# Two-layer hybrid of gated recurrence, banded and top-k attention with modulation

A Trainium2 kernel in raw Bass, and a series of changes to it. Each change is traced through the code, then its result is given.

Each of the `DEPTH` layers normalises and modulates the activations in `xy`, projects them by `w_in`, runs a gated recurrence and eight attention heads, and projects back by `w_out`. Weights stream through four ring slots: SP loads a chunk into `raw`, the scalar engine copies it to `w_hi`, GPSIMD writes the remainder to `w_lo`, and the tensor engine sums the three high and low products in `proj[0]` or `proj[1]`. The scalar and vector engines empty those banks and do the rotations, softmax, selection and recurrence. Counting semaphores order the engines: `raw_in`, `hi_ready`, `lo_ready` and `chunks_used` carry a chunk round the ring, and `bank_free` returns a `proj` bank. Some semaphores get a start count that SP adds first, and `hold` adds the same number to the threshold.

## The inputs

The reference program's inputs, by name, type and shape:

~~~text
x_prompt: float32 [1, 512, 2048]
x_sample: float32 [1, 64, 2048]
c_prompt: float32 [1, 2048]
c_sample: float32 [1, 2048]
state_conv: float32 [2, 1, 3, 1024]
state_lru: float32 [2, 1, 1024]
cache_band_k: float32 [2, 1, 256, 4, 128]
cache_band_v: float32 [2, 1, 256, 4, 128]
cache_dsa_k: float32 [2, 1, 256, 4, 128]
cache_dsa_v: float32 [2, 1, 256, 4, 128]
cache_dsa_idx_k: float32 [2, 1, 256, 64]
g_norm: float32 [2, 2048]
w_ada: float32 [2, 2048, 6144]
b_ada: float32 [2, 6144]
w_in: float32 [2, 2048, 7248]
conv_w: float32 [2, 4, 1024]
conv_b: float32 [2, 1024]
w_rg: float32 [2, 8, 128, 128]
b_rg: float32 [2, 1024]
w_ig: float32 [2, 8, 128, 128]
b_ig: float32 [2, 1024]
lru_lambda: float32 [2, 1024]
rel_bias: float32 [2, 4, 513]
g_branch: float32 [2, 2048]
w_out: float32 [2, 2048, 2048]
g_final: float32 [2048]
~~~

## The kernel

This version passes the check below. Parts that the changes do not touch are left out, as marked.

~~~python
from contextlib import ExitStack
import concourse.bass as bass
import numpy as np
from concourse import mybir
F32 = mybir.dt.float32
F32R = mybir.dt.float32r
BF16 = mybir.dt.bfloat16
ALU = mybir.AluOpType
ACT = mybir.ActivationFunctionType
AX = mybir.AxisListType
P = 128
D_MODEL, SEQ, DEC, PAST, DEPTH = 2048, 512, 64, 256, 2
KT = D_MODEL // P
T = SEQ + DEC
HALF = T // 2
D_LRU, HEADS, HD = 1024, 4, 128
G = D_LRU // P
IDX_HEADS, IDX_DIM, TOPK, TOPK_S = 16, 64, 128, 80
CHUNK, CONV_W, EPS, NEG, TAKEN = 64, 4, 1e-6, -1e30, -3e38
REL = 256
D_IN = 7248
SCALE = float(HD) ** -0.5
IDX_SCALE = float(IDX_DIM) ** -0.5 * float(IDX_HEADS) ** -0.5
ROPE_THETA = 500000.0
KI = 0
QI = 1
LRU = QI + 8
HEAD = LRU + 2 * G
OUT = HEAD + 8 * 4
TILES = OUT + KT
RING = 4
KC = 4
CHUNKS = TILES * 4
USES = ((TILES + 1) // 2, TILES // 2)
COL_KI = 7168
COLS = {"qi": 6144, "xa": 0, "za": 1024}
ADA = 3 * KT
NEW_K = SEQ + PAST
KEYS = NEW_K + DEC
NS = PAST + DEC
W = SEQ + 3 + DEC + 1
S0 = SEQ + 3
WH = W // 2
ACC = {1: 0, 2: 256, 3: 640, 4: 1152}
SEL = {0: 0, 1: 128, 2: 384, 3: 768, 4: 1280}
NK = {0: 128, 1: 256, 2: 384, 3: 512, 4: NS}
NQ = {0: P, 1: P, 2: P, 3: P, 4: DEC}
# ... lines 48 to 50 left out
def head_col(h, part):
    return 2048 + (h // HEADS) * 2048 + part * 512 + (h % HEADS) * P
def build(nc, inp, out, scratch):
    with ExitStack() as ctx:
        def sb(name, shape, dt=F32):
            return ctx.enter_context(nc.sbuf_tensor(name, shape, dt))
        started = []
        start = {}
        def sem(name, at=0):
            start[name] = at
            s = ctx.enter_context(nc.semaphore(name))
            if at:
                started.append((s, at))
            return s
        xy = sb("xy", [P, KT, T])
        act_hi = sb("act_hi", [P, KT, T], F32R)
        act_lo = sb("act_lo", [P, KT, T], F32R)
        raw = sb("raw", [P, RING, KC, P])
        w_hi = sb("w_hi", [P, RING, KC, P], F32R)
        w_lo = sb("w_lo", [P, RING, KC, P], F32R)
# ... lines 71 to 103 left out
        def cut(n):
            nonlocal at
            at += n
            return work[:, at - n:at]
# ... lines 108 to 118 left out
        k_tok = cut(5 * P).rearrange("p (b n) -> p b n", b=5)
        lb = [work[:, first + n * 584:first + (n + 1) * 584] for n in range(2)] \
            + [lbf[:, n * 584:(n + 1) * 584] for n in range(3)] \
            + [work[:, first + 2 * 584:first + 3 * 584]]
        vrow = lb[4][:, 0:2 * P].rearrange("p (a n) -> p a n", a=2)
        d_rot = lb[3]
        ada_w = work[:, :].rearrange("p (s k n) -> p s k n", s=4, k=KT)
        x_row = work[:, :].rearrange("p (s n) -> p s n", s=4)
        x_old = [work[:, n * T:(n + 1) * T] for n in range(4)]
        y_row = [work[:, 2048 + 2048 * j:4096 + 2048 * j] for j in range(2)]
        h_f = [lb[0][:, 0:T], lb[1][:, 0:T]]
        r_x = lb[2][:, 0:T]
        r_b = [lb[2 + j][:, 0:T] for j in range(3)]
        z_t = qi_raw
        proj = [ctx.enter_context(nc.psum_tensor(f"proj{b}", [P, 2, 512], F32)) for b in range(2)]
        misc = ctx.enter_context(nc.psum_tensor("misc", [P, 4, 512], F32))
# ... lines 135 to 144 left out
        c_ready = sem("c_ready")
        vec_in = sem("vec_in")
        vec_made = sem("vec_made")
        vec_ready = sem("vec_ready")
        ada_in = [sem(f"ada_in{s}") for s in range(4)]
        ada_used = sem("ada_used")
        mod_ready = sem("mod_ready")
        ss_made = sem("ss_made")
        ms_ready = sem("ms_ready")
        r_ready = sem("r_ready")
        norm_x = sem("norm_x")
        pad_ready = sem("pad_ready")
        h_split = sem("h_split")
        h_ready = sem("h_ready")
        raw_in = [sem(f"raw_in{s}") for s in range(RING)]
        hi_ready = sem("hi_ready")
        lo_ready = sem("lo_ready", RING)
        chunks_used = sem("chunks_used", RING)
        bank_free = [sem(f"bank_free{b}", 1) for b in range(2)]
        evac = sem("evac")
        swapped = sem("swapped")
        roped = sem("roped")
        rope_in = sem("rope_in")
        ci_in = sem("ci_in")
        ki_ready = sem("ki_ready")
        s_made = sem("s_made")
        s_read = sem("s_read", 1)
        idx_made = sem("idx_made", 1)
        idx_read = sem("idx_read", 1)
        relu_made = sem("relu_made")
        relu_used = sem("relu_used", 1)
        sel_ready = sem("sel_ready")
        t_made = sem("t_made", 1)
        t_read = sem("t_read", 1)
        exp_made = sem("exp_made")
        y_neg = sem("y_neg", 1)
        p_ready = sem("p_ready")
        o_made = sem("o_made", 1)
        o_read_a = sem("o_read_a", 1)
        o_read_v = sem("o_read_v", 1)
        zs_ready = sem("zs_ready", 1)
        gate_w_in = sem("gate_w_in")
        conv_ready = sem("conv_ready", 1)
        gates_made = sem("gates_made", 1)
        gates_read = sem("gates_read", 1)
        root_made = sem("root_made")
        hs_ready = sem("hs_ready", 1)
        hs_sq = sem("hs_sq")
        sq_made = sem("sq_made")
        sq_used = sem("sq_used", 1)
        bias_in = sem("bias_in")
        bias_ready = sem("bias_ready")
        ck_in = sem("ck_in")
        cv_in = sem("cv_in")
        ki_out = sem("ki_out", 16)
        tok_out = sem("tok_out", 16)
        sqc_ready = sem("sqc_ready")
        stat_ready = sem("stat_ready")
        stat_out = sem("stat_out", 16)
        old_in = [sem(f"old_in{s}") for s in range(4)]
        rel_rows = sem("rel_rows")
        rel_out = sem("rel_out")
        lam_exp = sem("lam_exp")
        x_new = sem("x_new")
        yn_made = sem("yn_made")
        yt_made = sem("yt_made")
        yt_read = sem("yt_read")
        y_out = [sem(f"y_out{s}") for s in range(2)]
        ticks = sem("ticks")
        def hold(eng, s, value):
            eng.wait_ge(s, value + start[s.name])
            eng.sem_inc(ticks, 1)
        def chunk_no(l, t, c):
            return l * CHUNKS + t * 4 + c
        def tile_made(eng, l, t):
            hold(eng, chunks_used, chunk_no(l, t, 4))
        block = ctx.enter_context(nc.Block())
        def wide(ps, n=HALF):
            return ps[:, :, 0:n]
        def halves(ap):
            return ap.rearrange("p (a n) -> p a n", a=2)
        def q_cols(b):
            return slice(b * P, b * P + NQ[b])
        def key_cols(b):
            return slice(0, NK[b]) if b < 4 else slice(SEQ, KEYS)
        PARTS = ((0, SEQ, 0), (SEQ, T, 1))
        T_EV = 3 + 8 * 8
        SQ_U = 32
        TOK = 32 * 16
        CONSTS = 9
        @block.sync
        def _(sp):
            for s, n in started:
                sp.sem_inc(s, n)
            for dst, src in (
                (ident[:, :], inp["ident"]), (swap_i[:, :], inp["swap_i"]), (swap_d[:, :], inp["swap_d"]),
                (selm[:, 0:P], inp["causal"]), (ones[:, :], inp["ones"]),
                (vrow[0:16, 0, :], inp["c_prompt"].rearrange("a (r p) -> (a r) p", p=P)),
                (vrow[16:32, 0, :], inp["c_sample"].rearrange("a (r p) -> (a r) p", p=P)),
                (vrow[32:48, 0, :], inp["g_final"].rearrange("(r p) -> r p", p=P)),
                (lbf[0:8, 0:384], inp["rel_bias"].rearrange("l h n -> (l h) n")[:, 129:513]),
            ):
                sp.dma_start(dst, src).then_inc(const_in, 16)
# ... lines 248 to 257 left out
            sp.wait_ge(rel_out, 32)
            sp.dma_start(scratch["windows"][:, 0:CHUNK, 0:CHUNK], inp["blocked"]).then_inc(rel_out, 16)
            sp.wait_ge(x_whole, 1)
            sp.dma_start(scratch["x_keep"][0], xy[:, :, :]).then_inc(x_kept, 16)
            sp.wait_ge(rel_out, 48)
            with sp.Fori(0, DEPTH) as l:
# ... lines 264 to 273 left out
                    src = {1: lambda a: a.rearrange("(r p) -> r p", p=P),
                           2: lambda a: a.rearrange("a (r p) -> (a r) p", p=P),
                           3: lambda a: a.rearrange("a b (r p) -> (a b r) p", p=P)}[len(src.shape)](src)
                    sp.dma_start(vrow[row:row + rows, int(n > 6), :], src).then_inc(vec_in, 16)
                hold(sp, tok_out, l * TOK)
                w_ada = inp["w_ada"][l].rearrange("(k p) n -> p k n", p=P)
                for s in range(4):
                    sp.dma_start(ada_w[:, s], w_ada[:, :, s * P:(s + 1) * P]).then_inc(ada_in[s], 16)
                with sp.Fori(1, ADA // 4) as j:
                    for s in range(4):
                        hold(sp, ada_used, l * ADA + j * 4 + (s - 3))
                        sp.dma_start(ada_w[:, s], w_ada[:, :, bass.ds(j * 512 + s * P, P)])\
                            .then_inc(ada_in[s], 16)
                sp.dma_start(rope[:, :, :], inp["rope_i"]).then_inc(rope_in, 16)
                sp.dma_start(ci[:, :, :], inp["cache_dsa_idx_k"][l, 0].rearrange("(b p) n -> p b n", p=P))\
                    .then_inc(ci_in, 16)
                w_in = inp["w_in"][l].rearrange("(k p) n -> p k n", p=P)
                w_out = inp["w_out"][l].rearrange("(k p) n -> p k n", p=P)
                def load(w, t, col, width=P):
                    for c in range(4):
                        hold(sp, lo_ready, chunk_no(l, t, c) + 1 - RING)
                        sp.dma_start(raw[:, c, :, 0:width],
                                     w[:, c * KC:(c + 1) * KC, bass.ds(col, width)]).then_inc(raw_in[c], 16)
                load(w_in, KI, COL_KI, 80)
                with sp.Fori(0, 8) as q:
                    load(w_in, QI + q, COLS["qi"] + q * P)
                with sp.Fori(0, G) as g:
                    load(w_in, LRU + 2 * g, COLS["xa"] + g * P)
                    hold(sp, gates_made, l * G + g)
                    sp.dma_start(w_rg[:, :], inp["w_rg"][l, g]).then_inc(gate_w_in, 16)
                    sp.dma_start(w_ig[:, :], inp["w_ig"][l, g]).then_inc(gate_w_in, 16)
                    load(w_in, LRU + 1 + 2 * g, COLS["za"] + g * P)
                def load_head_extras(h, values):
# ... lines 307 to 316 left out
                for h in range(8):
# ... lines 318 to 320 left out
                    if h == HEADS - 1:
                        sp.dma_start(rope[0:32, :, :], inp["rope_d"]).then_inc(rope_in, 16)
                    load(w_in, HEAD + 4 * h + 1, head_col(h, 1))
                    load(w_in, HEAD + 4 * h + 2, head_col(h, 2))
# ... lines 325 to 341 left out
                sp.wait_ge(yt_read, 4 * (b + 1))
                n = P if b < 4 else DEC
                dst = out["y_prompt"][0, b * P:(b + 1) * P, :] if b < 4 else out["y_sample"][0]
                sp.dma_start(dst, y_row[b % 2][0:n, :]).then_inc(y_out[b % 2], 16)
            sp.wait_ge(y_out[0], 48)
            sp.wait_ge(y_out[1], 32)
            hold(sp, tok_out, DEPTH * TOK)
            hold(sp, ki_out, DEPTH * 32)
            hold(sp, stat_out, DEPTH * 64)
            sp.wait_ge(x_kept, 16 + DEPTH * KT * 16)
        @block.gpsimd
        def _(pool):
            def split(l, t, width=P):
                for c in range(4):
                    pool.wait_ge(hi_ready, chunk_no(l, t, c) + 1)
                    pool.tensor_tensor(w_lo[:, c, :, 0:width], raw[:, c, :, 0:width],
                                       w_hi[:, c, :, 0:width].bitcast(F32), ALU.subtract)\
                        .then_inc(lo_ready, 1)
            with pool.Fori(0, DEPTH) as l:
                split(l, KI, 80)
                with pool.Fori(1, TILES) as t:
                    split(l, t)
        @block.tensor
        def _(pe):
            pe.wait_ge(const_in, CONSTS * 16)
            pe.transpose(proj[0][:, 0, 0:48], vrow[0:48, 0, :], ident[0:48, 0:48]).then_inc(vec_made, 1)
            for b in range(5):
                n = P if b < 4 else DEC
                pe.wait_ge(x_in[b % 4], 16 * (b // 4 + 1))
                for k4 in range(4):
                    e = 4 * b + k4
# ... lines 373 to 379 left out
            def sum_squares(ps, src):
                for half in range(2):
                    m = pe.matmul(ps[:, half, 0:HALF], ones[:, :], src[:, half * HALF:(half + 1) * HALF],
                                  start=True, stop=True)
                m.then_inc(ss_made, 1)
            with pe.Fori(0, DEPTH) as l:
                hold(pe, vec_in, (l + 1) * 160)
                hold(pe, x_whole, l + 1)
                pe.transpose(t_ps[:, 0:P], vrow[:, 0, :], ident[:, :])
                pe.transpose(o_ps[:, 0:48], vrow[0:48, 1, :], ident[0:48, 0:48]).then_inc(vec_made, 1)
                hold(pe, bank_free[0], l * USES[0])
                sum_squares(proj[0], sqx)
                pe.wait_ge(c_ready, 1)
                with pe.Fori(0, ADA // 4) as j:
                    for s in range(4):
                        hold(pe, ada_in[s], (l * (ADA // 4) + j + 1) * 16)
                        for k in range(KT):
                            m = pe.matmul(s_ps[0][:, bass.ds(j * 8 + 2 * s, 2)], ada_w[:, s, k, :],
                                          sc[:, k, :], start=(k == 0), stop=(k == KT - 1))
                        m.then_inc(ada_used, 1)
                def chunks(t, b, use, cs, width=P, acts=None):
                    for c in cs:
                        if c == 0:
                            pe.wait_ge(bank_free[b], l * USES[b] + use + 1)
                        if acts is not None:
                            pe.wait_ge(h_ready, l * 2 * KT + acts + (c + 1) * KC)
                        pe.wait_ge(lo_ready, chunk_no(l, t, c) + 1 + RING)
                        for kk in range(KC):
                            k = c * KC + kk
                            for half in range(2):
                                cols = slice(half * HALF, (half + 1) * HALF)
                                dst = proj[b][0:width, half, 0:HALF]
                                pe.matmul(dst, w_hi[:, c, kk, 0:width], act_hi[:, k, cols],
                                          start=(k == 0), stop=False)
                                pe.matmul(dst, w_hi[:, c, kk, 0:width], act_lo[:, k, cols],
                                          start=False, stop=False)
                            for half in range(2):
                                cols = slice(half * HALF, (half + 1) * HALF)
                                m = pe.matmul(proj[b][0:width, half, 0:HALF], w_lo[:, c, kk, 0:width],
                                              act_hi[:, k, cols], start=False, stop=(k == KT - 1))
                        m.then_inc(chunks_used, 1)
                def swap(t_evac, b, perm, src, n, keys=None):
                    hold(pe, evac, l * OUT + t_evac + 1)
# ... lines 423 to 434 left out
                def t_event(e):
                    hold(pe, t_read, l * T_EV + e)
                def scores(q, first=False):
                    hold(pe, roped, l * 17 + q + 2)
                    for e, (b, hh) in enumerate((b, hh) for b in (1, 2, 3, 4) for hh in range(2)):
                        hold(pe, idx_read, l * 64 + (8 * q + e - 1 if not first or e > 1 else 0))
                        rows = slice(64 * hh, 64 * hh + 64)
                        pe.matmul(s_ps[e % 2][0:NQ[b], 0:NK[b]], qi_rot[rows, q_cols(b)],
                                  ki_t[rows, key_cols(b)], start=True, stop=True).then_inc(idx_made, 1)
                chunks(KI, 0, 0, range(4), 80, acts=0)
                chunks(QI, 1, 0, (0, 1))
# ... lines 446 to 448 left out
                for b in range(2):
                    m = pe.transpose(t_ps[0:64, b * P:(b + 1) * P], ci[:, b, :], ident[:, :])
                m.then_inc(t_made, 1)
                chunks(QI, 1, 0, (2, 3))
                hold(pe, roped, l * 17 + 1)
                t_event(1)
                for b in range(5):
                    m = pe.transpose(t_ps[0:NQ[b], b * 80:b * 80 + 80], qi_raw[0:80, q_cols(b)],
                                     ident[0:80, 0:80])
                m.then_inc(t_made, 1)
                def query_tile(q, b, use, first=False):
                    chunks(QI + q, b, use, (0, 1))
                    swap(QI - 1 + q, 1 - b, swap_i[:, :], qi_raw, P)
                    chunks(QI + q, b, use, (2, 3))
                    if first:
                        hold(pe, ki_ready, l + 1)
                    scores(q - 1, first)
# ... lines 466 to 469 left out
                def recurrent_block(g, first=False):
# ... lines 471 to 482 left out
                    for n, w in enumerate((w_rg, w_ig)):
                        for half in range(2):
                            m = pe.matmul(misc[:, 2 * n + half, 0:WH], w[:, :],
                                          lb[1][:, half * WH:(half + 1) * WH], start=True, stop=True)
                    m.then_inc(gates_made, 1)
                recurrent_block(0, True)
                with pe.Fori(1, G) as g:
                    recurrent_block(g)
                def head_side(h, s):
                    q, k, e0 = q_t[h % 2], k_t[h % 2], 3 + 8 * h
                    def score(b):
                        if b < 2:
                            hold(pe, s_read, l * 40 + 5 * h)
                        else:
                            hold(pe, s_read, l * 40 + 5 * h + b - 1)
                        pe.matmul(s_ps[b % 2][0:NQ[b], 0:NK[b]], q[:, q_cols(b)], k[:, key_cols(b)],
                                  start=True, stop=True).then_inc(s_made, 1)
                    def turn(b, e):
                        t_event(e0 + e)
                        hold(pe, p_ready, l * 40 + 5 * h + b + 1)
                        for j in range(0, NK[b], P):
                            n = min(P, NK[b] - j)
                            m = pe.transpose(t_ps[0:n, j:j + NQ[b]], s_sb[b % 2][0:NQ[b], j:j + n],
                                             ident[0:NQ[b], 0:NQ[b]])
                        m.then_inc(t_made, 1)
                    def mix(b, e):
                        hold(pe, t_read, l * T_EV + e0 + e + 1)
# ... lines 510 to 517 left out
                        for j, v in enumerate(vs):
                            c = (b % 4) * P
                            m = pe.matmul(o_ps[:, c:c + NQ[b]], v,
                                          p_t[b % 2][0:v.shape[0], j * P:j * P + NQ[b]],
                                          start=(j == 0), stop=(j == len(vs) - 1), skip_group_check=True)
                        m.then_inc(o_made, 1)
                    if s == 0:
                        hold(pe, evac, l * OUT + HEAD + 4 * h + 3)
                        t_event(e0)
                        for b in range(4):
                            m = pe.transpose(t_ps[:, b * P:(b + 1) * P], k[:, q_cols(b)], ident[:, :])
                        m.then_inc(t_made, 1)
                        score(0)
                        score(1)
                    elif s == 1:
                        t_event(e0 + 1)
                        for b in range(4):
                            m = pe.transpose(t_ps[:, b * P:(b + 1) * P], v_t[:, q_cols(b)], ident[:, :])
                        m.then_inc(t_made, 1)
                    elif s == 2:
                        turn(0, 2)
# ... lines 539 to 543 left out
                    elif s == 4:
# ... lines 545 to 548 left out
                        for b in range(2):
                            m = pe.transpose(t_ps[:, (2 + b) * P:(3 + b) * P], ck[:, b, :], ident[:, :])
                        m.then_inc(t_made, 1)
                        mix(1, 3)
                    elif s == 5:
# ... lines 554 to 564 left out
                for h in range(9):
                    for s in range(8):
# ... lines 567 to 577 left out
                        elif s == 6:
                            hold(pe, stat_ready, l + 1)
                            pe.transpose(t_ps[0:64, 0:P], stat[:, :, :].rearrange("p a g -> p (a g)"),
                                         ident[:, :]).then_inc(t_made, 1)
                        if HEADS <= h < 8 and s in (2, 4):
                            part = s // 2 - 1
# ... lines 584 to 588 left out
                sum_squares(misc[:, 0:2], sqb[:, 2, :])
                def out_tile(j, b, use, first=False):
                    chunks(OUT + j, b, use, range(4), acts=KT if first else None)
                out_tile(0, 1, OUT // 2, True)
                out_tile(1, 0, OUT // 2 + 1)
                with pe.Fori(1, KT // 2) as jj:
                    out_tile(2 * jj, 1, jj + OUT // 2)
                    out_tile(2 * jj + 1, 0, jj + OUT // 2 + 1)
            pe.wait_ge(x_whole, DEPTH + 1)
            hold(pe, bank_free[0], DEPTH * USES[0])
            sum_squares(proj[0], sqx)
            pe.wait_ge(yn_made, KT)
            for b in range(5):
                n = P if b < 4 else DEC
                for k4 in range(4):
                    e = 4 * b + k4
# ... lines 605 to 611 left out
        def _(act):
            act.wait_ge(c_row_made, 1)
            act.activation(sq[:, 0:32], vec0[:, 0:32], ACT.Tanh, scale=0.5).then_inc(c_row_made, 1)
            def square(u, src, ready, value):
                hold(act, ready, value)
                hold(act, sq_used, u)
                act.activation(sq[:, :], src, ACT.Square).then_inc(sq_made, 1)
# ... lines 619 to 621 left out
            with act.Fori(0, DEPTH) as l:
# ... lines 623 to 627 left out
                def root(r, n):
                    hold(act, ms_ready, l * 4 + n + 1)
                    act.activation(r, r, ACT.Sqrt).then_inc(r_ready, 1)
                def upper(t, cs, width=P):
                    for c in cs:
                        hold(act, raw_in[c], (l * TILES + t + 1) * 16)
                        hold(act, chunks_used, chunk_no(l, t, c) + 1 - RING)
                        act.activation(w_hi[:, c, :, 0:width], raw[:, c, :, 0:width], ACT.Copy)\
                            .then_inc(hi_ready, 1)
                root(r_x, 0)
                hold(act, mod_ready, l + 1)
                for k in range(KT):
                    hold(act, norm_x, l * 2 * KT + k + 1)
# ... lines 641 to 649 left out
                def take(t, b, pairs, free):
                    for dst, src in pairs:
                        act.activation(dst, src, ACT.Copy)
                    act.drain().then_inc(evac, 1)
                    if free:
                        act.drain().then_inc(bank_free[b], 1)
                def t_take(e, pairs):
                    hold(act, t_made, l * T_EV + e + 1)
                    for dst, src in pairs:
                        act.activation(dst, src, ACT.Copy)
                    act.drain().then_inc(t_read, 1)
                upper(QI, range(4))
                tile_made(act, l, KI)
# ... lines 663 to 675 left out
                act.dma_start(out["p_dsa_idx_k"][l, 0].rearrange("(b p) n -> p b n", p=P),
                              kw_tok[:, 0:4, 0:IDX_DIM]).then_inc(ki_out, 16)
                act.dma_start(out["s_dsa_idx_k"][l, 0], kw_tok[0:DEC, 4, 0:IDX_DIM]).then_inc(ki_out, 16)
                def take_query(q, b):
                    tile_made(act, l, QI + q)
                    hold(act, roped, l * 17 + q + 1)
                    take(QI + q, b, [(halves(qi_raw[:, :]), wide(proj[b]))], False)
                take_query(0, 1)
                def relus(q, first=False):
                    for e, (b, hh) in enumerate((b, hh) for b in (1, 2, 3, 4) for hh in range(2)):
                        hold(act, idx_made, l * 64 + 8 * q + e + 1)
                        hold(act, relu_used, l * 64 + (8 * q + e - 1 if not first or e > 1 else 0))
                        act.activation(s_sb[e % 2][0:NQ[b], 0:NK[b]], s_ps[e % 2][0:NQ[b], 0:NK[b]],
                                       ACT.Relu, scale=IDX_SCALE).then_inc(idx_read, 1)
                def query_tile(q, b, first=False):
                    upper(QI + 1 + q, range(4))
                    take_query(q, b)
                    relus(q - 1, first)
# ... lines 694 to 697 left out
                def take_input(g):
                    tile_made(act, l, LRU + 2 * g)
                    hold(act, conv_ready, l * G + g)
                    hold(act, pad_ready, l + 1)
                    take(LRU, 1, [(lb[0][:, 3:3 + HALF], proj[1][:, 0, 0:HALF]),
                                  (lb[0][:, 3 + HALF:3 + SEQ], proj[1][:, 1, 0:SEQ - HALF]),
                                  (lb[0][:, S0 + 3:S0 + 3 + DEC], proj[1][:, 1, SEQ - HALF:HALF])], True)
                def take_gate_path(t, b, n):
                    tile_made(act, l, t)
                    hold(act, zs_ready, l * 16 + n)
                    act.activation(halves(z_t[:, :]), wide(proj[b]), ACT.Tanh, scale=0.5)
                    act.drain().then_inc(evac, 1)
                def gates(g):
                    hold(act, gates_made, l * G + g + 1)
                    hold(act, hs_ready, l * G + g)
                    for n in range(2):
                        act.activation(lb[2 + n][:, 0:W].rearrange("p (a n) -> p a n", a=2),
                                       misc[:, 2 * n:2 * n + 2, 0:WH], ACT.Tanh, scale=0.5,
                                       bias=hb[:, n, bass.ds(g, 1)])
                    act.drain().then_inc(gates_read, 1)
                    act.activation(lb[4][:, 0:W], lb[2][:, 0:W], ACT.Tanh,
                                   scale=sp_[:, 4, bass.ds(g, 1)], bias=sp_[:, 4, bass.ds(g, 1)])
# ... lines 720 to 724 left out
                def square_states(g):
                    hold(act, hs_ready, l * G + g + 1)
                    hold(act, sq_used, KT + l * SQ_U + g)
                    act.activation(sq[:, 0:SEQ], lb[4][:, 0:SEQ], ACT.Square)
                    act.activation(sq[:, SEQ:T], lb[4][:, S0:S0 + DEC], ACT.Square)
                    act.drain().then_inc(sq_made, 1)
# ... lines 731 to 746 left out
                def head_side(h, s):
                    q, k, e0 = q_t[h % 2], k_t[h % 2], 3 + 8 * h
                    kind = "band" if h < HEADS else "dsa"
                    def exp(b):
                        hold(act, y_neg, l * 40 + 5 * h + b + 1)
                        x = s_sb[b % 2][0:NQ[b], 0:NK[b]]
                        act.activation(x, x, ACT.Exp, scale=-1.0, bias=nmx[0:NQ[b], b % 2:b % 2 + 1],
                                       accum_out=rsum[0:NQ[b], b % 2:b % 2 + 1])
                        act.drain().then_inc(exp_made, 1)
# ... lines 756 to 764 left out
                    def give(name, dst, tile):
                        act.dma_start(dst, tile).then_inc(tok_out, 16)
# ... lines 767 to 794 left out
                    elif s == 7:
                        take_turned(4, 7)
                        hold(act, o_read_v, l * 16 + 2 * h + 1)
                        hold(act, sq_used, KT + l * SQ_U + G + h)
                        act.activation(sq[:, 0:SEQ], o_ps[:, 0:SEQ], ACT.Square).then_inc(o_read_a, 1)
                    elif s == 8:
                        hold(act, o_read_v, l * 16 + 2 * h + 2)
                        act.activation(sq[:, SEQ:T], o_ps[:, 0:DEC], ACT.Square)
                        act.drain().then_inc(o_read_a, 1)
                        act.drain().then_inc(sq_made, 1)
                def take_head(h, part):
# ... lines 806 to 820 left out
                for h in range(9):
                    for s in range(8):
# ... lines 823 to 835 left out
                        elif s == 6:
                            hold(act, stat_out, l * 64)
                            t_take(2, [(stat_r[:, :], t_ps[0:64, 0:P])])
                            for n, name in enumerate(("p_conv", "p_lru", "s_conv", "s_lru")):
                                rows = slice((0, 24, 32, 56)[n], (24, 32, 56, 64)[n])
                                dst = out[name][l]
                                dst = dst.rearrange("a (g p) -> (a g) p", p=P) if n % 2 else \
                                    dst.rearrange("a j (g p) -> (a j g) p", p=P)
                                act.dma_start(dst, stat_r[rows, :]).then_inc(stat_out, 16)
                        if h == 8 and s in (0, 3):
                            root(r_b[s // 3], 1 + s // 3)
# ... lines 847 to 852 left out
                def out_tile(j, last=False):
                    if not last:
                        upper(OUT + 1 + j, range(4))
                    square(KT + l * SQ_U + KT + j, xy[:, j, :] if isinstance(j, int)
                           else xy[:, bass.ds(j, 1), :].rearrange("p a n -> p (a n)"),
                           x_new, l * KT + j + 1)
                    act.dma_start(scratch["x_keep"][l + 1, :, j], xy[:, j, :] if isinstance(j, int)
                                  else xy[:, bass.ds(j, 1), :].rearrange("p a n -> p (a n)"))\
                        .then_inc(x_kept, 16)
                with act.Fori(0, KT - 1) as j:
                    out_tile(j)
                out_tile(KT - 1, True)
            act.wait_ge(ms_ready, DEPTH * 4 + 1)
            act.activation(r_x, r_x, ACT.Sqrt).then_inc(r_ready, 1)
            for b in range(5):
# ... lines 868 to 876 left out
        def _(dve):
            def tt(o, a, b, op):
                return dve.tensor_tensor(o, a, b, op)
            def stt(o, a, s, b, op0, op1):
                return dve.scalar_tensor_tensor(out=o, in0=a, scalar=s, in1=b, op0=op0, op1=op1)
            dve.memset(sqx, 0.0)
            dve.wait_ge(const_in, CONSTS * 16)
            for n in range(2):
                dve.tensor_scalar(lbf[0:8, 384 + n * P:384 + (n + 1) * P], ones[0:8, :], lbf[0:8, 383:384],
                                  None, ALU.mult)
            dve.drain().then_inc(rel_rows, 1)
            dve.wait_ge(vec_made, 1)
            dve.tensor_copy(vec0[:, :], proj[0][:, 0, 0:48]).then_inc(c_row_made, 1)
# ... lines 890 to 893 left out
            dve.drain()
            dve.tensor_scalar(sc[:, :, :], sc[:, :, :], 0.5, None, ALU.mult).then_inc(c_ready, 1)
            for b in range(5):
                n = P if b < 4 else DEC
# ... lines 898 to 903 left out
            def add_squares(dst, u):
                hold(dve, sq_made, u + 1)
                tt(dst, dst, sq[:, :], ALU.add)
                dve.drain().then_inc(sq_used, 1)
            for k in range(KT):
                add_squares(sqx, k)
            dve.drain().then_inc(x_whole, 1)
            def mean_square(ps, dst, n, value):
                hold(dve, ss_made, value)
                dve.tensor_scalar(halves(dst), wide(ps), 1.0 / n, EPS, ALU.mult, ALU.add)
                dve.drain()
                dve.reciprocal(dst, dst)
                dve.drain().then_inc(ms_ready, 1)
            with dve.Fori(0, DEPTH) as l:
                hold(dve, vec_made, l + 2)
                dve.tensor_copy(vec1[:, :], t_ps[:, 0:P])
                dve.tensor_copy(vec2[:, :], o_ps[:, 0:48])
                dve.drain().then_inc(vec_ready, 1)
                dve.tensor_scalar(hg[:, :], vec2[:, 0:KT], 0.5, None, ALU.mult)
                dve.tensor_scalar(hb[:, :, :], vec1[:, V1["b_rg"]:V1["lam"]]
# ... lines 924 to 943 left out
                stt(p_, z_, 2.0, p_, ALU.mult, ALU.mult)
                dve.drain()
                tt(p_, p_, m_, ALU.add)
                dve.drain()
                dve.tensor_scalar(sp_[:, 4, :], p_, 2.0, None, ALU.mult)
                dve.tensor_scalar(sp_[:, 5, :], p_, -4.0, None, ALU.mult)
                hold(dve, ada_used, (l + 1) * ADA)
                made = s_ps[0][:, 0:2 * ADA].rearrange("p (j a) -> p j a", a=2)
                for a in range(2):
                    tt(mod[:, :, a], made[:, :, a], vec1[:, 0:ADA], ALU.add)
                dve.drain()
                for a in range(2):
                    stt(mod[:, KT:2 * KT, a], mod[:, KT:2 * KT, a], 1.0,
                        vec1[:, V1["g_norm"]:V1["g_norm"] + KT], ALU.add, ALU.mult)
                dve.drain().then_inc(mod_ready, 1)
                def lower(k, src, base):
                    hold(dve, h_split, l * 2 * KT + base + k + 1)
                    tt(act_lo[:, k, :], src, act_hi[:, k, :].bitcast(F32), ALU.subtract)\
                        .then_inc(h_ready, 1)
# ... lines 963 to 976 left out
                def rotate(n, raw_parts, rot, b, table):
                    hold(dve, swapped, l * 17 + n + 1)
                    rows = rot.shape[0]
                    tt(halves(rot), wide(proj[b])[0:rows], halves(rope[0:rows, 1, :]), ALU.mult)
                    dve.drain().then_inc(bank_free[b], 1)
                    for x, a, z in raw_parts:
                        tt(x, x, rope[0:rows, 0, a:z], ALU.mult)
                    dve.drain()
# ... lines 985 to 988 left out
                def query(q, b, first=False):
                    if not first:
                        hold(dve, idx_made, l * 64 + 8 * q)
                    rotate(q + 1, [(qi_raw[:, :], 0, T)], qi_rot[:, :], b, 0)
                    tt(qi_rot[:, :], qi_rot[:, :], qi_raw[:, :], ALU.add)
                    dve.drain().then_inc(roped, 1)
                def add_scores(q):
                    for e, (b, hh) in enumerate((b, hh) for b in (1, 2, 3, 4) for hh in range(2)):
                        hold(dve, idx_read, l * 64 + 8 * q + e + 1)
                        a = acc[0:NQ[b], ACC[b]:ACC[b] + NK[b]]
                        stt(a, s_sb[e % 2][0:NQ[b], 0:NK[b]],
                            kw_tok[0:NQ[b], b, bass.ds(IDX_DIM + 2 * q + hh, 1)], a, ALU.mult, ALU.add)\
                            .then_inc(relu_used, 1)
                        if hh == 0:
                            dve.drain()
# ... lines 1004 to 1018 left out
                def best(blocks, rows):
                    for n, b in enumerate(blocks):
                        dve.max(top8[0:rows, n, :], acc[0:rows, ACC[b]:ACC[b] + NK[b]])
                    dve.drain()
                    for n, b in enumerate(blocks):
                        a = acc[0:rows, ACC[b]:ACC[b] + NK[b]]
                        dve.match_replace(a, top8[0:rows, n, :], a, TAKEN)
                    dve.drain()
                def col(v, base, g):
                    return v[:, bass.ds(base + g, 1)]
                def convolve(g):
# ... lines 1030 to 1046 left out
                def gate_path(t, b, dst):
                    hold(dve, evac, l * OUT + t + 1)
                    stt(halves(dst), halves(z_t[:, :]), 1.0, wide(proj[b]), ALU.add, ALU.mult)
                    dve.drain().then_inc(bank_free[b], 1)
                    dve.drain().then_inc(zs_ready, 1)
                def tile(v, j):
                    return v[:, bass.ds(j, 1), :].rearrange("p a n -> p (a n)")
# ... lines 1054 to 1074 left out
                def recurrent_block(g, first=False):
                    if not first:
                        recur(g - 1)
                    convolve(g)
                    for _ in range(2):
                        best((1, 2, 3), P)
                    gate_path(LRU + 1 + 2 * g, 0, tile(xy, g))
# ... lines 1082 to 1100 left out
                    def normalise(b):
                        hold(dve, exp_made, l * 40 + 5 * h + b + 1)
                        r = rinv[0:NQ[b], b % 2:b % 2 + 1]
                        dve.reciprocal(r, rsum[0:NQ[b], b % 2:b % 2 + 1])
                        dve.drain()
                        x = s_sb[b % 2][0:NQ[b], 0:NK[b]]
                        dve.tensor_scalar(x, x, r, None, ALU.mult)
                        dve.drain().then_inc(p_ready, 1)
# ... lines 1109 to 1172 left out
                def out_tile(j, jj, s):
                    b = (OUT + s) % 2
                    tile_made(dve, l, OUT + j)
                    hold(dve, old_in[s], (l * 4 + jj + 1) * 16)
                    x = tile(xy, j)
                    for half, a, z, w in ((0, 0, HALF, 0), (1, HALF, SEQ, 0), (1, SEQ, T, 1)):
                        gate = mod[:, bass.ds(2 * KT + j, 1), w:w + 1].rearrange("p a n -> p (a n)")
                        stt(x[:, a:z], proj[b][:, half, a - half * HALF:z - half * HALF], gate,
                            x_old[s][:, a:z], ALU.mult, ALU.add)
                    dve.drain().then_inc(bank_free[b], 1)
                    dve.drain().then_inc(x_new, 1)
                    add_squares(sqx, KT + l * SQ_U + KT + j)
# ... lines 1185 to 1188 left out
            mean_square(proj[0], r_x, D_MODEL, DEPTH * 4 + 1)
            dve.wait_ge(x_kept, 16 + DEPTH * KT * 16)
            dve.wait_ge(r_ready, DEPTH * 4 + 1)
            for k in range(KT):
                stt(xy[:, k, :], xy[:, k, :], vec0[:, 32 + k:33 + k], r_x, ALU.mult, ALU.mult)\
                    .then_inc(yn_made, 1)
_INS = ["x_prompt", "x_sample", "c_prompt", "c_sample", "state_conv", "state_lru", "cache_band_k",
# ... lines 1196 to 1198 left out
_OUTS = {
# ... lines 1200 to 1209 left out
def _rotary(rows, group, width):
    pos = np.concatenate([np.arange(SEQ), PAST + np.arange(DEC)]).astype(np.float32)
    half = width // 2
    inv = np.float32(ROPE_THETA) ** (-np.arange(half, dtype=np.float32) / np.float32(half))
    ang = pos[None] * inv[:, None].astype(np.float32)
    table = np.zeros((rows, 2, T), np.float32)
    table[:, 0] = 1
    for r in range(0, rows, group):
        table[r:r + half, 0] = table[r + half:r + width, 0] = np.cos(ang)
        table[r:r + half, 1] = -np.sin(ang)
        table[r + half:r + width, 1] = np.sin(ang)
    return table
def _swaps(rows, group, width):
    m = np.zeros((rows, rows), np.float32)
    for r in range(0, rows, group):
        for n in range(width):
            m[r + n, r + (n + width // 2) % width] = 1
    return m
def _constants():
    import ml_dtypes
    causal = np.zeros((P, P), np.float32)
    causal[0:CHUNK, CHUNK:] = NEG
    return {
        "ident": np.eye(P, dtype=np.float32), "ones": np.ones((P, P), np.float32),
        "swap_i": _swaps(P, 64, 16), "swap_d": _swaps(32, 32, 32),
        "causal": causal.astype(ml_dtypes.bfloat16), "blocked": np.full((8, CHUNK, CHUNK), NEG, np.float32),
        "rope_i": _rotary(P, 64, 16), "rope_d": _rotary(32, 32, 32),
    }
def kernel(**inputs):
    import concourse.bacc as bacc
    from concourse.bass_utils import run_bass_kernel_spmd
    nc = bacc.Bacc("TRN2", target_bir_lowering=False, num_devices=1)
    arrays, ins, outs = {}, {}, {}
    for name in _INS:
        arrays[f"in_{name}"] = np.ascontiguousarray(inputs[name])
    for name, a in _constants().items():
        arrays[f"in_{name}"] = a
    for name, a in arrays.items():
        ins[name[3:]] = nc.dram_tensor(name, a.shape, mybir.dt.from_np(a.dtype), kind="ExternalInput").ap()
    for name, shape in _OUTS.items():
        outs[name] = nc.dram_tensor(f"out_{name}", shape, F32, kind="ExternalOutput").ap()
    scratch = {
        "rows": nc.dram_tensor("rel_rows", (8, 640), F32, kind="Internal").ap(),
        "windows": nc.dram_tensor("rel_windows", (8, P, 512), F32, kind="Internal").ap(),
        "x_keep": nc.dram_tensor("x_keep", (DEPTH + 1, P, KT, T), F32, kind="Internal").ap(),
    }
    build(nc, ins, outs, scratch)
    r = run_bass_kernel_spmd(nc, [arrays], core_ids=[0])
    return tuple(r.results[0][f"out_{name}"] for name in _OUTS)
~~~

## The check

Each version is built for the chip and then run in the instruction-level simulator with its race detector on. The run must end, and the outputs must be finite and agree with the reference within bounds. A version can fail by a data race (a PSUM bank conflict among them), a semaphore race, a deadlock, NaN or inf, wrong values, a read of memory that it has not written, or a refusal by the build. The simulator fills memory that was never written with NaN and refuses most reads of bytes that still belong to an earlier tile.

## Change 1, to the kernel above

~~~diff
--- before.py
+++ after.py
@@ -231,14 +231,14 @@
         T_EV = 3 + 8 * 8
         SQ_U = 32
         TOK = 32 * 16
-        CONSTS = 9
+        CONSTS = 8
         @block.sync
         def _(sp):
             for s, n in started:
                 sp.sem_inc(s, n)
             for dst, src in (
                 (ident[:, :], inp["ident"]), (swap_i[:, :], inp["swap_i"]), (swap_d[:, :], inp["swap_d"]),
-                (selm[:, 0:P], inp["causal"]), (ones[:, :], inp["ones"]),
+                (ones[:, :], inp["ones"]),
                 (vrow[0:16, 0, :], inp["c_prompt"].rearrange("a (r p) -> (a r) p", p=P)),
                 (vrow[16:32, 0, :], inp["c_sample"].rearrange("a (r p) -> (a r) p", p=P)),
                 (vrow[32:48, 0, :], inp["g_final"].rearrange("(r p) -> r p", p=P)),
@@ -1226,13 +1226,10 @@
             m[r + n, r + (n + width // 2) % width] = 1
     return m
 def _constants():
-    import ml_dtypes
-    causal = np.zeros((P, P), np.float32)
-    causal[0:CHUNK, CHUNK:] = NEG
     return {
         "ident": np.eye(P, dtype=np.float32), "ones": np.ones((P, P), np.float32),
         "swap_i": _swaps(P, 64, 16), "swap_d": _swaps(32, 32, 32),
-        "causal": causal.astype(ml_dtypes.bfloat16), "blocked": np.full((8, CHUNK, CHUNK), NEG, np.float32),
+        "blocked": np.full((8, CHUNK, CHUNK), NEG, np.float32),
         "rope_i": _rotary(P, 64, 16), "rope_d": _rotary(32, 32, 32),
     }
 def kernel(**inputs):
~~~

The change removes the `causal` constant and its load into `selm[:, 0:P]`, and lowers `CONSTS` from 9 to 8. Two things are to be checked: whether every element of `selm[:, 0:P]` that is read later has been written by some remaining instruction, and whether the loads still listed bring `const_in` to exactly `CONSTS * 16`.

`SEL` gives query block 0 the column offset 0 and `NK[0]` gives it 128 keys, so `selm[:, 0:P]` is that block's mask. The DMA of `inp["causal"]` filled it: zero, with `NEG` in rows 0 to 63 of columns 64 to 127. The diff deletes this transfer and its host table and puts no memset or copy in their place. The selection does not stand in for it: `add_scores` visits blocks 1 to 4, and `best((1, 2, 3), P)` ranks blocks 1 to 3. Block 0 has exactly `TOPK` = 128 keys, so it needs no ranking, yet `score(0)` computes its scores in the heads. Its mask columns are left as memory that nothing filled.

Eight loads remain: `ident`, `swap_i`, `swap_d`, `ones`, three into `vrow` and one into `lbf`. They bring `const_in` to 8 × 16 = 128, which is `CONSTS * 16`, so both printed waits on it pass. The kernel therefore runs on to the sparse heads, and applying block 0's mask there reads bytes of `selm` that were never written.

Verdict: it reads memory that it has not written, or goes out of bounds.

Result: the version read memory that it had not written, or went out of bounds.

~~~text
RuntimeError: Attempt to read data for sbuf tensor selm (id: 18) accessed memory that's uninitialized
~~~

## Change 2, to the kernel above

~~~diff
--- before.py
+++ after.py
@@ -363,6 +363,7 @@
                     split(l, t)
         @block.tensor
         def _(pe):
+            pe.sem_inc(chunks_used, RING)
             pe.wait_ge(const_in, CONSTS * 16)
             pe.transpose(proj[0][:, 0, 0:48], vrow[0:48, 0, :], ident[0:48, 0:48]).then_inc(vec_made, 1)
             for b in range(5):
@@ -400,7 +401,7 @@
                 def chunks(t, b, use, cs, width=P, acts=None):
                     for c in cs:
                         if c == 0:
-                            pe.wait_ge(bank_free[b], l * USES[b] + use + 1)
+                            pe.wait_ge(bank_free[b], l * USES[b] + use)
                         if acts is not None:
                             pe.wait_ge(h_ready, l * 2 * KT + acts + (c + 1) * KC)
                         pe.wait_ge(lo_ready, chunk_no(l, t, c) + 1 + RING)
~~~

The change has the tensor engine add `RING` to `chunks_used` at its start and lowers the `bank_free` wait in `chunks` by one. Two things are to be checked: whether the waits on `chunks_used` in `upper` and `tile_made` pass only after the matmuls they stand for, and whether the `bank_free` wait holds `chunks` until `proj[b]` has been read by its previous user.

SP already adds `RING` = 4 to `chunks_used`, and `hold` adds the matching `start` to each threshold. The new `pe.sem_inc(chunks_used, RING)` adds 4 more, and no threshold rises. In layer 0, `upper(QI, range(4))` at `c` = 0 has `chunk_no` 4 and waits for 5. The count is 8 with no chunk finished, so the wait passes. Its other wait is `raw_in[0]`, whose load needs `lo_ready` at 5. The tensor engine starts tile `KI`, chunk 0, on that same `lo_ready` value of 5. Nothing orders those matmuls, which read `w_hi[:, c, kk, 0:width]` in slot 0, before the scalar engine overwrites slot 0 with the chunk of `QI`.

`tile_made` is one tile early for the same reason, but `tile_made(act, l, KI)` stands after `upper(QI, range(4))`.

The `bank_free` wait is a second fault: SP's start of 1 meets a threshold of 1, so a tile with `use` 1 needs no release. `KI` and `QI` both have `use` 0, so this comes later. The overwrite of `w_hi` races first.

Verdict: it fails with a data race.

Result: the version failed with a data race.

~~~text
RaceCondition: Single-core race (core 0)
WRITE(w_hi) without proper synchronization with prior op READ(w_hi) which is PE instruction #857, but this WRITE is only synchronized with PE instructions through #853.
Prior Instruction I-2467 :  PE Matmult out=[dt.float32@proj0_set+512:[[1024, 80], [1, 288]]] in=[dt.float32r@act_lo_set+288:[[9216, 128], [1, 288]], dt.float32r@w_hi_set:[[2048, 128], [1, 80]]] start_tensor_calc=False stop_tensor_calc=False tile_size=(128, 128) tile_position=(0, 0) 
Current Instruction I-9528 : ACT Activation out=[dt.float32r@w_hi_set:[[2048, 128], [1, 512]]] in=[dt.float32@raw_set:[[2048, 128], [1, 512]], 0, 1, 0] func=ActivationFunctionType.Copy  update:S[hi_ready]++1
~~~

## Change 3, to the kernel above

~~~diff
--- before.py
+++ after.py
@@ -231,14 +231,14 @@
         T_EV = 3 + 8 * 8
         SQ_U = 32
         TOK = 32 * 16
-        CONSTS = 9
+        CONSTS = 8
         @block.sync
         def _(sp):
             for s, n in started:
                 sp.sem_inc(s, n)
             for dst, src in (
                 (ident[:, :], inp["ident"]), (swap_i[:, :], inp["swap_i"]), (swap_d[:, :], inp["swap_d"]),
-                (selm[:, 0:P], inp["causal"]), (ones[:, :], inp["ones"]),
+                (ones[:, :], inp["ones"]),
                 (vrow[0:16, 0, :], inp["c_prompt"].rearrange("a (r p) -> (a r) p", p=P)),
                 (vrow[16:32, 0, :], inp["c_sample"].rearrange("a (r p) -> (a r) p", p=P)),
                 (vrow[32:48, 0, :], inp["g_final"].rearrange("(r p) -> r p", p=P)),
@@ -880,6 +880,9 @@
             def stt(o, a, s, b, op0, op1):
                 return dve.scalar_tensor_tensor(out=o, in0=a, scalar=s, in1=b, op0=op0, op1=op1)
             dve.memset(sqx, 0.0)
+            dve.memset(selm[:, 0:P], 0.0)
+            dve.drain()
+            dve.memset(selm[0:CHUNK, CHUNK:P], NEG)
             dve.wait_ge(const_in, CONSTS * 16)
             for n in range(2):
                 dve.tensor_scalar(lbf[0:8, 384 + n * P:384 + (n + 1) * P], ones[0:8, :], lbf[0:8, 383:384],
@@ -1226,13 +1229,10 @@
             m[r + n, r + (n + width // 2) % width] = 1
     return m
 def _constants():
-    import ml_dtypes
-    causal = np.zeros((P, P), np.float32)
-    causal[0:CHUNK, CHUNK:] = NEG
     return {
         "ident": np.eye(P, dtype=np.float32), "ones": np.ones((P, P), np.float32),
         "swap_i": _swaps(P, 64, 16), "swap_d": _swaps(32, 32, 32),
-        "causal": causal.astype(ml_dtypes.bfloat16), "blocked": np.full((8, CHUNK, CHUNK), NEG, np.float32),
+        "blocked": np.full((8, CHUNK, CHUNK), NEG, np.float32),
         "rope_i": _rotary(P, 64, 16), "rope_d": _rotary(32, 32, 32),
     }
 def kernel(**inputs):
~~~

The change drops the `causal` load and its `CONSTS` count and has the vector engine build the same block of `selm` with two memsets. Two things are to be checked: whether every reader of `selm[:, 0:P]` is ordered after both memsets without relying on `const_in`, and whether the two memsets, in their order, leave the values that the `causal` table held.

Both memsets stand on the vector engine ahead of its `const_in` wait, with `dve.drain()` between them. After them come `dve.drain().then_inc(rel_rows, 1)` and every later signal of that engine. The scalar engine passes `hold(act, mod_ready, l + 1)` before its heads, and `mod_ready` is posted by a later drain. The tensor engine's `chunks(KI, 0, 0, range(4), 80, acts=0)` waits for `h_ready`, which `lower` posts later still. Work in the heads on any of the three engines thus follows both memsets without `const_in`. Eight loads remain, and 8 × 16 = 128 matches `CONSTS * 16`.

The first memset writes 0.0 to all 128 × 128 elements; the second then writes `NEG` to rows 0 to 63, columns 64 to 127. The table was zeros with `causal[0:CHUNK, CHUNK:] = NEG` and `CHUNK` = 64, which is the same region. The table was bf16 and came by a DMA from SP. The DMA page of the Trainium skill says that such a DMA cannot cast, so `selm` is bf16 and the memset stores `NEG` in the table's own type.

Verdict: it passes the check.

Result: the version passed the check.
